# A change to a kernel

A Trainium2 kernel in raw Bass. Each change is traced through the code before it is run; then its result is given, and at the end why.

## The inputs

From the reference program:

~~~python
D_MODEL = 1024
BATCH = 1
SEQ = 512
DEPTH = 1
D_PLE = 256
HEAD_DIM = 64
ROPE_DIM = HEAD_DIM // 4
ROPE_THETA = 500000.0
N_HEADS_A = 8
N_HEADS_B = 8
WIDTH_A = N_HEADS_A * HEAD_DIM
WIDTH_B = N_HEADS_B * HEAD_DIM
N_IDX_HEADS = 8
IDX_DIM = 64
TOPK_MAX = 256
Q_BLOCK = 128
EPS = 1e-6
NEG = -1e30
SPLITS = (WIDTH_A, HEAD_DIM, HEAD_DIM, WIDTH_A,
          N_IDX_HEADS * IDX_DIM, IDX_DIM, N_IDX_HEADS,
          WIDTH_B, WIDTH_B, WIDTH_B, N_HEADS_B, WIDTH_B)
D_IN = sum(SPLITS)
DEPTH_2 = 2
GRID_W = 64
CTX_LEN = 256
D_MIX = D_MODEL
BRANCH_W = D_MIX // 2
A_HEADS = 8
A_QK = BRANCH_W // (2 * A_HEADS)
A_V = 2 * A_QK
CONV_W = 3
C_HEADS = 8
C_HEAD_DIM = BRANCH_W // C_HEADS
NA_KH = 8
NA_KW = 16
D_GROUPS = 8
D_GROUP_W = BRANCH_W // D_GROUPS
ROPE_BASE = 10000.0
N_EVEN = (DEPTH_2 + 1) // 2
N_ODD = DEPTH_2 // 2
EVEN_IN = 8 * BRANCH_W
ODD_IN = 6 * BRANCH_W
_drawn_inputs = setup_inputs
def setup_inputs(seed=0):
    out = dict(first_inputs(seed))
    for name, value in second_inputs(seed + 1).items():
        if name != "x":
            out[name + "_2"] = value
    return out
def setup_inputs(seed=0):
    import zlib
    import numpy as np
    out = dict(_drawn_inputs(seed))
    spreads = {}
    factors = {'g_post': 13.034,
     'g_ple': 17.108,
     'lam_a_2': 64.0,
     'subln_a_2': 34.301,
     'rpb_c_2': 38.17,
     'b_mod_2': 7.485,
     'norm_pre_2': 2.787,
     'norm_post_2': 3.896}
    for name, (base, spread) in spreads.items():
        noise = np.random.default_rng([zlib.crc32(name.encode()), seed]).standard_normal(out[name].shape)
        drawn = base * np.exp(spread * noise) if base else spread * noise
        out[name] = __import__('jax').numpy.asarray(drawn.astype(out[name].dtype))
    for name, factor in factors.items():
        out[name] = (out[name] * factor).astype(out[name].dtype)
    return out
~~~

## The kernel

This version passes the check below. Parts that the changes do not touch are left out, as marked.

~~~python
from contextlib import ExitStack
import numpy as np
import concourse.bass as bass
from concourse import mybir
F32 = mybir.dt.float32
F32R = mybir.dt.float32r
ALU = mybir.AluOpType
ACT = mybir.ActivationFunctionType
AX = mybir.AxisListType
P = 128
S = 512
L = 256
D = 1024
NK = D // P
ST = S // P
# ... lines 16 to 40 left out
NEAR_FROM = (0, 64, 192, 256)
# ... lines 42 to 47 left out
UNITS = {}
_n = 0
for _name, _k in STREAM:
    UNITS[_name] = list(range(_n, _n + _k))
    _n += _k
N_UNITS = _n
GRANULES = []
# ... lines 55 to 62 left out
N_GRANULES = len(GRANULES)
# ... lines 64 to 106 left out
def lay_out(a):
# ... lines 108 to 111 left out
    part = {n: w[:, o[j]:o[j + 1]] for j, n in enumerate(
        ("qa", "ka", "va", "ga", "qi", "ki", "wi", "qb", "kb", "vb", "fb", "gb"))}
# ... lines 114 to 133 left out
    stream = np.zeros((4 * N_GRANULES, P, 512), f)
# ... lines 135 to 144 left out
        stream[places] = chunks[f"mod{l}_{i}"].reshape(NK, P, 512)
    stream = np.ascontiguousarray(
# ... lines 147 to 165 left out
    for t, first in enumerate(NEAR_FROM):
        q, key = place[P * t:P * t + P, None], place[None, first:first + WINDOW]
# ... lines 168 to 181 left out
class Attention:
# ... lines 183 to 188 left out
    def next_preps(self, i):
        length = 4 if self.maps == 2 else 2 * self.tiles
        group, at = divmod(i, length)
        at -= 1 if self.maps == 2 else 2
        return (group + 1, at) if at in (0, 1) and (group + 1) * length < self.steps else None
def build(nc, dram, out):
    with ExitStack() as ctx:
# ... lines 196 to 200 left out
        XH, XL = (sb(n, [P, NK, S], F32R) for n in ("x_high", "x_low"))
        CH, CL = (sb(n, [P, NK, L], F32R) for n in ("ctx_high", "ctx_low"))
# ... lines 203 to 205 left out
        BH, BL = (sb(n, [P, 4, S], F32R) for n in ("b_high", "b_low"))
        B_BOTH = nc.alloc_sbuf_tensor_at("b_both", [P, 8 * S], dtype=F32R, offset=nc.sbuf_base - 4 * 8 * S)
        KH, KL = (sb(n, [P, 4, S + L], F32R) for n in ("k_high", "k_low"))
        QM = sb("q_masked", [P, 4, 2, S], F32R)
        WH, WL = (sb(n, [P, ROOM, 512], F32R) for n in ("w_high", "w_low"))
        RAW = sb("w_raw", [P, 2, 4, 512])
# ... lines 212 to 229 left out
        CHA, CLA = (t[:, :, :].rearrange("p (a two) n -> p a (two n)", two=2) for t in (CH, CL))
# ... lines 231 to 244 left out
        bank_full = [sem(f"bank_full{b}") for b in range(8)]
        bank_free = [sem(f"bank_free{b}") for b in range(8)]
        raw_in = [sem(f"raw_in{s}") for s in range(2)]
        w_hi, w_lo, w_used = sem("w_hi"), sem("w_lo"), sem("w_used")
        named = {}
        def sig(name):
            if name not in named:
                named[name] = sem(name)
            return named[name]
        def tile_in(t):
            return sig(f"x_in{t}" if t < ST else f"ctx_in{t - ST}")
        before, begun, tile_norm = {}, {}, {}
# ... lines 257 to 277 left out
        PLACE, before_in_place = {}, {}
# ... lines 279 to 288 left out
        fills, count, turn = {}, [0] * 8, {}
        unit_done = {}
        fed, ended = {"i": [], "ab": [], "n": [], "e": []}, {}
        closed, closed_at = [], {}
        def filled(eng, key):
            b, n = fills[key]
            eng.wait_ge(bank_full[b], n + 1)
# ... lines 296 to 299 left out
        def frees(ins, key):
            ins.then_inc(bank_free[fills[key][0]], 1)
# ... lines 302 to 318 left out
        PREPS = {}
# ... lines 320 to 329 left out
        def place_before(name, p):
            p, first = p - 4, PREPS["n"] if name == "n" else 0
# ... lines 332 to 437 left out
        N_G = arena(10240, 4, S)
        N_ROW = GROW[:, :, :].rearrange("p a n -> p (a n)")
        N_BROW, N_NROW = (MA[:, 2 * n:2 * n + 2, :].rearrange("p a n -> p (a n)") for n in range(2))
        N_O = arena(8192, ST, D)
        N_X = arena(3072, 3, D)
        gate_row = lambda layer, i: (MROW if layer else GROW)[:, i % 2, :]
        PAIR_BIAS = lambda h: N_B[:, 4 * (h % 2):4 * (h % 2) + 4, :].rearrange("p t n -> p (t n)")
        qm_last = {}
        IDENT_R, CAUSAL_R, HEAD_R = MASKR[:, 0:P], MASKR[:, P:2 * P], MASKR[:, 2 * P:]
        @block.tensor
        def _(pe):
            def open_bank(key, b):
                fills[key] = (b, count[b])
                if count[b]:
                    pe.wait_ge(bank_free[b], count[b])
                if b in tied:
                    pe.wait_ge(*tied.pop(b))
                count[b] += 1
                return BANK[b]
            def open_two(key, b):
                open_bank(key, b)
                if count[b + 1]:
                    pe.wait_ge(bank_free[b + 1], count[b + 1])
                tied[b + 1] = (bank_free[b], count[b])
                return PS[:, 512 * b:512 * b + 1024]
# ... lines 463 to 466 left out
            def next_bank(key):
                n = turn[pool[0]] = turn.get(pool[0], -1) + 1
                return open_bank(key, pool[0][n % len(pool[0])])
            def fills_bank(mm, key):
                mm.then_inc(bank_full[fills[key][0]], 1)
            used, tied, unit_read = [0], {}, set()
            by_k = lambda hi, lo, n: [(hi[:, k, :], lo[:, k, :]) for k in range(n)]
            X, C, B, CA = (by_k(*p) for p in ((XH, XL, NK), (CH, CL, NK), (BH, BL, 4), (CHA, CLA, 4)))
# ... lines 475 to 477 left out
            def tiles(chunk, k, x, c=None, part="xc"):
                units, spec = UNITS[chunk], SPEC[chunk]
                u = units[k]
                pe.wait_ge(w_hi, u + 1)
                pe.wait_ge(w_lo, u + 1)
                wh, wl = PLACE[u]
                mine = [i for i, s in enumerate(spec) if s[0][-1] in part or ("x" in part and s[0][-1] != "c")]
                gives_back = part == "xc" or u in unit_read
                unit_read.add(u)
                for i in mine:
# ... lines 488 to 490 left out
                    first, last = kk == 0, kk == len(units) * len(spec) // n_tiles - 1
                    acc = next_bank(key) if first else BANK[fills[key][0]]
                    hi, lo = (c if kind.endswith("c") else x)[kk]
                    if kind == "fc":
                        one, two = slice(a, a + P), slice(a + P, b)
                        for n, (w, r) in enumerate(((wh, hi), (wh, lo), (wl, hi))):
                            pe.matmul(acc[:, 0:L], w[:, one], r, start=(first and n == 0), stop=False)
                        passes = ((wh[:, two], hi), (wh[:, two], lo), (wl[:, two], hi))
# ... lines 499 to 502 left out
                    else:
                        rows = slice(P * j, P * j + P)
# ... lines 505 to 510 left out
                    if last:
                        fills_bank(mm, key)
                        bk, n = fills[key]
                        if i == mine[-1] and gives_back:
                            unit_done[u] = (bank_full[bk], n + 1)
                    elif i == mine[-1] and gives_back:
                        used[0] += 1
                        mm.then_inc(w_used, 1)
                        unit_done[u] = (w_used, used[0])
                    yield
            def slim(chunk):
                units = UNITS[chunk]
                for part, x in enumerate((X, C)):
                    key = (chunk, part)
                    acc = open_bank(key, 6 + part)
                    for k in range(NK):
                        u = units[k // 4]
                        pe.wait_ge(w_hi, u + 1)
                        pe.wait_ge(w_lo, u + 1)
                        w = slice(P * (k % 4), P * (k % 4) + P)
                        wh, wl = (t[:, w] for t in PLACE[u])
                        hi, lo = x[k]
                        o = acc[:, 0:hi.shape[-1]]
                        for n, (l, r) in enumerate(((wh, hi), (wh, lo), (wl, hi))):
                            mm = pe.matmul(o, l, r, start=k == 0 and n == 0, stop=k == NK - 1 and n == 2)
                        if k == NK - 1:
                            fills_bank(mm, key)
                            closed.append(key)
                            if part:
                                unit_done[u] = (bank_full[fills[key][0]], fills[key][1] + 1)
                        elif part and k == 3:
                            used[0] += 1
                            mm.then_inc(w_used, 1)
                            unit_done[u] = (w_used, used[0])
# ... lines 545 to 548 left out
            def stream(*chunks):
                for chunk in chunks:
                    for k in range(len(UNITS[chunk])):
                        yield from tiles(chunk, k, X)
            def feed(phase, pieces, n):
                before = set(unit_done)
                for _ in range(n):
                    next(pieces, None)
                new = set(unit_done) - before
                fed[phase].append(max(new) if new else (fed[phase] or [-1])[-1])
                for chunk, units in UNITS.items():
                    if units[-1] in new:
                        ended[chunk] = (phase, len(fed[phase]) - 1)
                while closed:
                    closed_at[closed.pop(0)] = (phase, len(fed[phase]) - 1)
            def modulate(layer, i, half):
                g = GRANULE["m", (layer, i), half]
                pe.wait_ge(raw_in[g % 2], 16 * (g // 2 + 1))
                key = (f"mod{layer}_{i}", 0)
                acc = BANK[fills[key][0]] if half else next_bank(key)
                for j in range(4):
                    mm = pe.matmul(acc[32 * j:32 * j + 32, :], MX[:, 4 * half + j, :], RAW[:, g % 2, j, :],
                                   start=half == 0, stop=half == 1)
                if half:
                    fills_bank(mm, key)
                else:
                    mm.then_inc(sig("mod_half"), 1)
            def modulate_whole(layer, i, bank):
                key = (f"mod{layer}_{i}", 0)
                acc = open_bank(key, bank)
                for half in range(2):
                    g = GRANULE["m", (layer, i), half]
                    pe.wait_ge(raw_in[g % 2], 16 * (g // 2 + 1))
                    for j in range(4):
                        mm = pe.matmul(acc[32 * j:32 * j + 32, :], MX[:, 4 * half + j, :], RAW[:, g % 2, j, :],
                                       start=half == 0, stop=half == 1)
                    if not half:
                        mm.then_inc(sig("mod_half"), 1)
                fills_bank(mm, key)
            def turn_row(layer, i, acc):
# ... lines 589 to 592 left out
                fills_bank(mm, ("modT", layer, i))
            def turn_due():
                while due:
                    layer, i = due.pop()
                    turn_row(layer, i, next_bank(("modT", layer, i)))
            def gemm(chunk, x, c=None, ready=None, midway=None, part="xc"):
                n = len(UNITS[chunk])
                for k in range(n):
# ... lines 601 to 604 left out
                        modulate(*GUEST[chunk], int(k > 1))
                    if k == min(3, n - 2):
                        turn_due()
                    if k == 5 and midway:
# ... lines 609 to 642 stand in the diff
                    for t in range(tiles):
                        mm = pe.transpose(acc[:, P * t:P * t + P], src[t][:, P * k:P * k + P], ident)
                    fills_bank(mm, (name, k))
            def turn_pairs(name, src, pairs=range(NK // 2)):
                for p in pairs:
                    acc = next_bank((name, p))
# ... lines 649 to 652 left out
                    fills_bank(mm, (name, p))
            def score_pair(keys, banks, prep, t, kh, kl, more=()):
                pe.wait_ge(sig("qm"), prep + 1)
                qh, ql = (q[:, P * t:P * t + P] for q in query_place(prep))
                accs = [open_bank(key, bank)[:, 0:kh.shape[-1]] for key, bank in zip(keys, banks)]
                passes = [(qh, kh), (ql, kh), (qh, kl)]
                for n, (q, k) in enumerate(passes):
                    for hh, acc in enumerate(accs):
                        rows = half_of(hh)
                        mm = pe.matmul(acc, q[rows, :], k[rows, :], start=n == 0, stop=not more and n == 2)
                        if not more and n == 2:
                            fills_bank(mm, keys[hh])
                qm_last[prep] = keys[-1]
                return accs
            pe.wait_ge(sig("ident_in"), 16)
            accs = [next_bank(("xT", k)) for k in range(NK)]
            for t in range(ST):
                pe.wait_ge(sig("xn"), t + 1)
                for k in range(NK):
                    mm = pe.transpose(accs[k][:, P * t:P * t + P], A_X[:, t, P * k:P * k + P], ident)
                    if t == ST - 1:
                        fills_bank(mm, ("xT", k))
            gemm("keys", X, ready=turned("xT"))
            gemm("qi", X)
            unit("qa", 0, X)
            unit("qa", 1, X)
# ... lines 679 to 681 left out
            acc = next_bank(("vw", 0))
            for t in range(ST):
                mm = pe.transpose(acc[:, P * t:P * t + P], A_KF[:, 1, P * t:P * t + P], ident)
            fills_bank(mm, ("vw", 0))
            pool[0] = ALL
            for k in range(2, NK):
                unit("qa", k, X)
            pe.wait_ge(sig("ki_split"), 2)
            pool[0] = UPPER
            pieces, n_pieces = stream("qb", "kb"), 2 * 4 * NK
            for first in range(0, len(INDEX), 4):
                for i in (first, first + 2):
# ... lines 694 to 707 left out
            def score_both(s):
# ... lines 709 to 721 left out
                accs = score_pair(keys, (s % 4, s % 4 + 1), prep_of(name, pr), t, kh, kl, more=name == "b")
                if name == "b":
                    for hh, acc in enumerate(accs):
                        rows, head = slice(64 * hh, 64 * hh + 40), 2 * pr + hh
                        pe.matmul(acc, HEAD_R[rows, head:head + 1].broadcast_to((40, P)), CT[rows, 0:w],
                                  start=False, stop=False)
                    for hh, acc in enumerate(accs):
                        fills_bank(pe.matmul(acc[:, P * t:w], IDENT_R, CAUSAL_R, start=False, stop=True), keys[hh])
            def turn_both(s):
# ... lines 731 to 733 left out
                acc = open_bank(key, 4 + i % 2)
                for kt in range(ATT[name].tile(i) + 1):
                    mm = pe.transpose(acc[:, P * kt:P * kt + P], A_P[:, i % 4, P * kt:P * kt + P], ident)
                fills_bank(mm, key)
            def values_both(n):
# ... lines 739 to 743 left out
                acc = open_bank(key, 5)
                for duo in (d - 1, d):
# ... lines 746 to 748 left out
                    own = slice(P * (duo % 2), P * (duo % 2) + P)
# ... lines 750 to 755 left out
                fills_bank(mm, key)
            pool[0] = LAST
            pieces = stream(*NARROW)
# ... lines 759 to 769 left out
            gemm("mb0", X)
            gemm("mb1", X)
# ... lines 772 to 774 left out
            def turn_input(k):
                if k == 3:
                    pe.wait_ge(sig("p_in"), 16 * ST)
                    turns("pT", ST, M_PIN, range(2))
# ... lines 779 to 785 stand in the diff
                def ready(k):
                    if k in (1, 2):
                        pool[0] = turning
                        turns(name, ST, src, range(2 * k + 2, 2 * k + 4))
                        pool[0] = summing
                    done(k)
# ... lines 792 to 796 left out
            gemm("pg0", X, ready=behind("x1T", rows_of(M_X), (4, 5), pool[0], turned("x1T")))
# ... lines 798 to 806 left out
            by_tiles("pg1", X, last_pair)
            def gate_rows(layer, parts=(4, 5)):
                for i in parts:
                    consumed(pe, (f"mod{layer}_{i}", 0))
                    for v in range(2 - layer):
                        key = ("modG", layer, i, v)
                        acc = next_bank(key)
                        fills_bank(pe.matmul(acc[:, :], SEL[:, 2 + P * v:2 + P * v + P], gate_row(layer, i),
                                             start=True, stop=True), key)
            pe.wait_ge(sig("cT_lo"), NK // 2)
            pool[0] = (5, 7)
            for k in range(NK):
                unit("e_q", k, X, C, "c")
            pool[0] = (4, 6)
            for k in range(4):
                unit("e_k", k, X, C, "c")
# ... lines 823 to 826 left out
            for k in range(4, NK):
                unit("e_k", k, X, C, "c")
            pool[0] = (5, 7, 1, 2)
            gemm("e_q", X, C, ready=behind("x2T", G_XN, (3, 0), pool[0], split("x2T_lo")), part="x")
            pool[0] = (3, 0, 4, 6)
            gemm("e_k", X, C, part="x")
            for k in range(NK):
                pool[0] = (5, 7, 1, 2, 4, 6)
                unit("e_v", k, X, C)
            pool[0] = ALL
            def score_even(s):
                x, pr, t, hh = EVEN[s]
                w, head, c = keys_of(s), 2 * pr + hh, P * t if x else S + P * t
                for kind in "kq":
# ... lines 841 to 847 stand in the diff
                        mm = pe.matmul(acc[:, c0:c1], q, k[:, c0:c1], start=True, stop=True)
                    fills_bank(mm, key)
            def turn_even(s, c):
                pe.wait_ge(sig("e_p"), s + 1)
                key = ("e", "T", s, c)
                acc = open_bank(key, 4)
                for kt in range(c, min(keys_of(s) // P, c + 4)):
                    mm = pe.transpose(acc[:, P * (kt - c):P * (kt - c) + P], map_place(s, 0)[:, P * kt:P * kt + P], ident)
                fills_bank(mm, key)
            def values_even(d):
# ... lines 858 to 865 left out
                acc = open_bank(key, 5)
# ... lines 867 to 871 left out
                fills_bank(mm, key)
            pieces, n = (piece for chunk in SLIM for piece in slim(chunk)), len(EVEN)
            for s in range(n):
# ... lines 875 to 885 left out
                if s in TURN_AFTER:
                    turn_row(*TURN_AFTER[s], open_bank(("modT", *TURN_AFTER[s]), 5))
            pool[0] = APART_E
            turn_even(n - 3, 0)
            unit("gc", 0, X, C)
            turn_even(n - 3, 4)
            unit("gc", 1, X, C)
            turn_even(n - 2, 0)
            values_even(n // 2 - 2)
            unit("gc", 2, X, C)
            turn_even(n - 2, 4)
            unit("gc", 3, X, C)
            turn_even(n - 1, 0)
            unit("gc", 4, X, C)
            turn_even(n - 1, 4)
            for k in range(5, NK):
                unit("gc", k, X, C)
                if k == 5:
                    values_even(n // 2 - 1)
                if k >= 5:
                    for i in range(2 * (k - 5), 2 * (k - 5) + 2):
                        pe.wait_ge(sig("sq"), i + 1)
                        key = ("ms", SIX[i])
                        acc = open_bank(key, 4 + i % 2)
                        fills_bank(pe.matmul(acc[:, :], square("ones_blk"), E_SQ[:, SIX[i], :], start=True, stop=True), key)
            pool[0] = GATED
            for _ in zip(tiles("e_ga", 0, X, C), tiles("e_ga", 1, X, C)):
# ... lines 913 to 916 left out
            for k in range(2, NK):
                unit("e_ga", k, X, C)
                if k == 4:
                    pool[0] = MEANS
                    gate_rows(0, (5,))
                    pool[0] = GATED
            mixed = [(BH[:, k, :], BL[:, k, :]) for k in range(4)] + X[:4]
            mixed_c = [(KH[:, k, 0:L], KL[:, k, 0:L]) for k in range(4)] + C[:4]
# ... lines 925 to 931 stand in the diff
            pool[0] = (5, 4)
            for k in range(4):
                unit("eo1", k, mixed, mixed_c, "c")
            pe.wait_ge(sig("x3n"), ST)
# ... lines 936 to 938 left out
            for k in range(4, NK):
                unit("eo1", k, mixed, mixed_c, "c")
# ... lines 941 to 946 left out
            gemm("n_q", X, ready=behind("x3T", G_X3N, (2, 6), pool[0], split("x3T_lo")), midway=turn_context)
            pe.wait_ge(sig("c3T_lo"), NK // 2)
            pool[0] = (5, 4, 2, 6, 3, 7, 0)
            gemm("n_k", X, C)
            pool[0] = (1, 5, 4, 2, 6, 3)
            gemm("n_v", X, C)
# ... lines 953 to 955 left out
            def score_near(d):
# ... lines 957 to 959 left out
                accs = [open_bank(key, 2 * (d % 2) + hh) for hh, key in enumerate(keys)]
                qh, ql = (q[:, P * t:P * t + P] for q in query_place(prep_of("n", pr)))
                first = NEAR_FROM[t]
                parts = ((slice(0, WINDOW), slice(first, first + WINDOW)), (slice(WINDOW, WINDOW + L), slice(S, S + L)))
                for out, of in parts:
                    kh, kl = KH[:, pr, of], KL[:, pr, of]
                    for n, (q, k) in enumerate(((qh, kh), (ql, kh), (qh, kl))):
                        for hh, acc in enumerate(accs):
                            rows = half_of(hh)
                            mm = pe.matmul(acc[:, out], q[rows, :], k[rows, :], start=n == 0, stop=n == 2)
                            if out.start and n == 2:
                                fills_bank(mm, keys[hh])
# ... lines 972 to 975 left out
            def turn_near(s):
                pe.wait_ge(sig("n_p"), s + 1)
                key, p = ("n", "T", s), N_P[s % 4]
                acc = open_bank(key, 4)
                for n in range(4):
                    mm = pe.transpose(acc[:, P * n:P * n + P], p[:, P * n:P * n + P], ident)
                fills_bank(mm, key)
            def values_near(d):
# ... lines 984 to 992 left out
                acc = open_bank(key, 5)
                for n, v in enumerate(near_values(t)):
# ... lines 995 to 998 left out
                fills_bank(mm, key)
            pool[0] = LAST
            steps = ATT["n"].steps
            pieces, n_pieces, n_feeds = stream("gn0", "gn1", "gd0", "gd1"), 4 * 4 * 4, steps + 2
# ... lines 1003 to 1012 left out
            gemm("ud", X)
            gate_rows(1)
            gemm("dft", B, ready=turned("ud"))
            for j in range(4):
                consumed(pe, ("dft", j))
                acc = next_bank(("fmix", j))
                pe.matmul(acc[:, 0:HALF + 1], square("dft_c"), N_F[:, j, 0:HALF + 1], start=True, stop=True)
                fills_bank(pe.matmul(acc[:, HALF + 1:S], square("dft_s"), N_F[:, j, HALF + 1:S], start=True, stop=True),
# ... lines 1021 to 1037 stand in the diff
        def _(pool):
# ... lines 1039 to 1045 stand in the diff
                                       PLACE[u][0].bitcast(F32), ALU.subtract).then_inc(w_lo, 1)
            def low_query(name, pr):
                p = prep_of(name, pr)
                high, out = query_place(p)
                pool.wait_ge(sig("qm_hi"), p + 1)
# ... lines 1051 to 1057 left out
            for s in range(len(BOTH)):
                if s % 8 == 2 and s // 8 < 7:
                    group = s // 8 + 1
                    low_query("ab"[group // 4], group % 4)
# ... lines 1062 to 1085 left out
        columns_of = lambda rows, t: rows.rearrange("(r c) n -> c r n", c=COLUMNS)[16 * t:16 * t + 16]
        @block.sync
        def _(sp):
            for t in range(ST):
                sp.dma_start(A_X[:, t, :], dram["x"][P * t:P * t + P, :]).then_inc(sig(f"x_in{t}"), 16)
            def stacked(kind, head):
# ... lines 1092 to 1094 left out
                for m in range(2):
                    for n, part in enumerate(parts):
# ... lines 1097 to 1102 left out
            def stacks(step):
                if step < 0:
                    consumed(sp, ("e_k", 4))
                    sp.wait_ge(sig("ke_lo"), 1)
                    sp.wait_ge(sig("q_low"), 1)
# ... lines 1108 to 1111 left out
                if step == 1:
                    consumed(sp, ("e_k", 5))
                    sp.wait_ge(sig("ke_lo"), 4)
                    sp.wait_ge(sig("q_low"), 4)
# ... lines 1116 to 1120 left out
                if step == PAIR_STEPS + 1:
# ... lines 1122 to 1124 left out
                    for hh in range(2):
                        sp.wait_ge(sig(f"k_stacked{hh}"), 96 * 3)
                    stacked("q", 5)
                if step == 2 * PAIR_STEPS - 1:
                    for hh in range(2):
                        sp.wait_ge(sig(f"q_stacked{hh}"), 96 * 3)
# ... lines 1131 to 1133 left out
            def swap(chunk, src, out):
                for at in (0, 64):
                    for a, b in ((0, 8), (8, 0)):
                        sp.dma_start(out[at + a:at + a + 8], src[at + b:at + b + 8]).then_inc(sig(f"{chunk}_swapped"), 16)
            STACK_STEPS = (-1, 1, PAIR_STEPS - 2, PAIR_STEPS + 1, 2 * PAIR_STEPS - 1)
            made = 0
            def split_in(u):
                if u <= UNITS["ub_0"][-1]:
                    return 0
                return min([f // 2 + 1 for f, last in enumerate(fed["e"]) if last + ROOM >= u], default=len(EVEN))
# ... lines 1144 to 1147 left out
            for g in range(N_GRANULES):
# ... lines 1149 to 1152 left out
                if g == 2:
                    sp.dma_start(SQC[:, 1:, :], dram["squares"][1:].rearrange("a p n -> p a n")).then_inc(sig("consts_in"), 16)
                    sp.dma_start(SEL[:, :], dram["sel"]).then_inc(sig("consts_in"), 16)
                    sp.dma_start(LAM[:, :], dram["lam"].broadcast_to((P, P))).then_inc(sig("consts_in"), 16)
                    sp.dma_start(TAB[:, :, :], dram["tables"][0:2].rearrange("a p n -> p a n")).then_inc(sig("tab_a_in"), 16)
                if g == granule_of(UNITS["qi"][0]) + 2:
                    sp.wait_ge(sig("swap_clear"), 1)
                    consumed(sp, ("keys", 0))
                    swap("keys", A_KF[:, 0, :], K_SWAPPED)
                if g == granule_of(UNITS["qa"][0]) + 2:
                    sp.wait_ge(sig("ct_hi"), 2)
                    sp.wait_ge(sig("ct_lo"), 2)
                    for j in range(4):
                        consumed(sp, ("qi", j))
                    swap("qi", A_QI, A_SWAPPED)
                if g == granule_of(UNITS["qb"][0]) + 2:
                    sp.wait_ge(sig("rope_a_out"), 5)
                    for j in range(4):
                        consumed(sp, ("qa", j))
                    swap("qa", A_QA, A_SWAPPED)
                if g >= 2 and GRANULES[g - 2][0] == "w":
                    done = 4 * (GRANULES[g - 2][1] + 1)
                    sp.wait_ge(w_hi, done)
                    sp.wait_ge(w_lo, done)
                elif g >= 2:
                    _, mod, half = GRANULES[g - 2]
                    if half:
# ... lines 1180 to 1185 stand in the diff
                for c in range(2 if t < ST - 1 else 1):
                    part = slice(512 * c, 512 * c + 512)
                    sp.wait_ge(sig("x4"), 2 * t + c + 1)
                    sp.dma_start(columns_of(out, t)[:, :, part], N_O[:, t, part]).then_inc(sig("stored"), 16)
        scr = lambda c, n=1: SM[:, c:c + n]
        @block.scalar
        def _(act):
            at = [0]
            def high(upto):
# ... lines 1195 to 1201 stand in the diff
                    act.copy(PLACE[u][0], RAW[:, g % 2, u % 4, :]).then_inc(w_hi, 1)
                    at[0] += 1
            def ahead(chunk):
                high(UNITS[chunk][-1] + ROOM - 1)
            def link(ins):
# ... lines 1207 to 1210 left out
            def rms(name, n, src, ready, junk, c=SSQ, each=False):
                squares_summed, b = stage("squares_summed", name, n)
                for t in range(n):
# ... lines 1214 to 1217 left out
                    if each:
                        root_made, r = stage("root_made", name, n)
                        act.wait_ge(squares_summed, b + t + 1)
                        act.activation(scr(c + t), scr(c + t), ACT.Sqrt, bias=col("eps"), scale=1.0 / D)\
# ... lines 1222 to 1226 left out
                act.activation(scr(c, n), scr(c, n), ACT.Sqrt, bias=col("eps"), scale=1.0 / D)\
                   .then_inc(root_made, 1)
            def norm_tile(name, t, src, c):
# ... lines 1230 to 1232 left out
                act.activation(scr(c + t), scr(c + t), ACT.Sqrt, bias=col("eps"), scale=1.0 / D)\
# ... lines 1234 to 1261 left out
            act.dma_start(COLS[:, :], dram["cols"]).then_inc(sig("cols_in"), 16)
            act.dma_start(ident, dram["squares"][0]).then_inc(sig("ident_in"), 16)
# ... lines 1264 to 1296 left out
            for c, q, scale in (("qi", A_QI, 1.0), ("qa", A_QA, -0.125)):
# ... lines 1298 to 1304 left out
                if c == "qi":
                    high(UNITS["qa"][5])
                    act.wait_ge(sig("rope_a_out"), 1)
                    for i, own in KEY_HALVES:
                        for rows in (own, half_of(1) if own == half_of(0) else half_of(0)):
                            act.copy(BH[rows, i, :], A_KF[own, 0, :]).then_inc(sig("ki_hi"), 1)
# ... lines 1311 to 1388 left out
            for s in range(len(BOTH) + 5):
# ... lines 1390 to 1400 left out
                if s % 8 == 1 and s // 8 < 7:
                    group = s // 8 + 1
                    (prep_a if group < 4 else prep_b)(group % 4)
            for t in range(ST):
                act.dma_start(M_PIN[t], dram["p"][P * t:P * t + P, :]).then_inc(sig("p_in"), 16)
# ... lines 1406 to 1442 left out
            high(UNITS["wo1"][3])
            act.wait_ge(sig("mrg_lo"), 8)
            for t in range(ST):
                act.dma_start(M_X[:, t, :], dram["x"][P * t:P * t + P, :]).then_inc(sig(f"x_in{t}"), 16)
            for r, v in enumerate((M_GPOST, M_GPLE)):
                act.dma_start(v, dram["rows"][r:r + 1, :].broadcast_to((P, D))).then_inc(sig("norm_rows_in"), 16)
            high(UNITS["wo1"][6])
# ... lines 1450 to 1452 left out
            high(UNITS["wo1"][-1])
            for t in range(ST):
                consumed(act, ("wo0", t))
                consumed(act, ("wo1", t))
# ... lines 1457 to 1459 left out
            for c in range(2):
                if c:
                    act.wait_ge(sig("x1"), ST)
                    for t in range(LT):
                        act.dma_start(G_CX[:, t, :], dram["ctx"][P * t:P * t + P, :]).then_inc(sig(f"ctx_in{t}"), 16)
# ... lines 1465 to 1468 left out
            for k in range(NK):
# ... lines 1470 to 1474 left out
            def affine_pairs(name):
                for p in range(NK // 2):
# ... lines 1477 to 1490 left out
            high(UNITS["pg1"][-1])
            affine_pairs("cT")
            for t in range(ST):
# ... lines 1494 to 1499 stand in the diff
                act.wait_ge(sig("ge"), 5 + t)
                norm_tile("e", t, M_E[t], 4)
            high(UNITS["e_k"][5])
# ... lines 1503 to 1507 left out
            def affine_split(name, halfway):
                for k in range(NK):
# ... lines 1510 to 1513 left out
            for t in range(ST):
                act.dma_start(dram["x2"][P * t:P * t + P, :], M_X[:, t, :]).then_inc(sig("x2_out"), 16)
            act.dma_start(TAB[:, :, :], dram["tables"][2:4].rearrange("a p n -> p a n")).then_inc(sig("tab_e_in"), 16)
# ... lines 1517 to 1542 left out
            def exps_even(s, m):
# ... lines 1544 to 1549 left out
                b = fills[key][0]
# ... lines 1551 to 1604 left out
            act.dma_start(E_BROW, dram["rows"][4:5, :].broadcast_to((P, D))).then_inc(sig("gate_rows0_in"), 16)
            act.dma_start(E_NROW, dram["rows"][2:3, :].broadcast_to((P, D))).then_inc(sig("gate_rows0_in"), 16)
# ... lines 1607 to 1651 left out
            def x3_ready(t):
                act.wait_ge(sig("x3"), t + 1)
                act.dma_start(dram["x3"][P * t:P * t + P, :], E_O[:, t, :]).then_inc(sig("x3_out"), 16)
# ... lines 1655 to 1680 left out
            for h in range(2):
                act.dma_start(PAIR_BIAS(h), dram["bias"][h]).then_inc(sig(f"bias_in{h}"), 16)
# ... lines 1683 to 1687 left out
            for i in range(6):
                ps = filled(act, ("n_k", i))
                p = 2 * (i - 4)
                hi, k = (KH[:, i, 0:S], ps) if i < 4 else (KH[:, p:p + 2, S:S + L], pair(ps))
                act.copy(hi, k).then_inc(sig("nk_hi"), 1)
# ... lines 1693 to 1701 left out
            def exps_n(i, t):
# ... lines 1703 to 1707 left out
                if t == ST - 1 and i // (2 * ST) + 1 < HEADS // 2:
                    h = 2 * (i // (2 * ST)) + hh
                    act.dma_start(PAIR_BIAS(h), dram["bias"][h + 2]).then_inc(sig(f"bias_in{hh}"), 16)
# ... lines 1711 to 1761 left out
            act.dma_start(N_BROW, dram["rows"][5:6, :].broadcast_to((P, D))).then_inc(sig("gate_rows1_in"), 16)
            act.dma_start(N_NROW, dram["rows"][3:4, :].broadcast_to((P, D))).then_inc(sig("gate_rows1_in"), 16)
# ... lines 1764 to 1781 left out
            for t in range(3):
                act.dma_start(N_X[:, t, :], columns_of(dram["x3"], t)).then_inc(sig(f"x_in{t}"), 16)
            act.dma_start(N_QT[:, 0:2, :].rearrange("p a n -> p (a n)"), columns_of(dram["x3"], 3)).then_inc(sig("x_in3"), 16)
            high(UNITS["oo1"][-1])
# ... lines 1786 to 1790 left out
            act.activation(scr(95), scr(95), ACT.Sqrt)
            for t in range(ST):
                ps = filled(act, ("oo1", t))
                act.activation(M_JUNK[:, 0:512], ps[:, :], ACT.Square, accum_out=scr(8 + t)).then_inc(sig("out_squared"), 1)
                act.wait_ge(sig("out_squared"), ST + t + 1)
# ... lines 1796 to 1802 stand in the diff
            def link(ins):
                dve_step[0] += 1
                ins.then_inc(sig("dve_step"), 1)
                dve.wait_ge(sig("dve_step"), dve_step[0])
# ... lines 1807 to 1835 left out
            def low(out, x, hi, hi_name, n):
                dve.wait_ge(sig(hi_name), n)
                return dve.tensor_tensor(out, x, hi.bitcast(F32), ALU.subtract)
# ... lines 1839 to 1847 left out
            for k in range(NK):
# ... lines 1849 to 1860 left out
            dve.tensor_reduce(scr(80, 2), lam4[:, :, 0, :], AX.X, ALU.add).then_inc(sig("lam_dot"), 1)
# ... lines 1862 to 2045 left out
            for c, name, q, g, hi, lo in (("ga", "oa", A_QA, GA, BH, BL), ("gb", "ob", A_QB, GB, CHA, CLA)):
# ... lines 2047 to 2051 left out
                for j in range(4):
                    dve.wait_ge(sig(f"{name}_g"), j + 1)
                    low(lo[:, j, :], q[:, j, :], hi[:, j, :], f"{name}_hi", j + 1).then_inc(sig(f"{name}_lo"), 1)
# ... lines 2055 to 2077 left out
                frees(dve.tensor_copy(M_O[:, t, 512:1024], ps[:, :]), ("wo1", t))
# ... lines 2079 to 2376 left out
INPUTS = ("stream", "x", "ctx", "p", "cols", "rows", "squares", "tables", "sel", "lam", "bias")
def kernel(**inputs):
# ... lines 2379 to 2382 left out
    dram = {n: nc.dram_tensor(n, arrays[n].shape, F32, kind="ExternalInput").ap() for n in INPUTS}
    for n in ("x2", "x3"):
        dram[n] = nc.dram_tensor(n + "_kept", (S, D), F32, kind="Internal").ap()
# ... lines 2386 to 2389 left out
~~~

## The check

Each version is built for the chip and then run in the instruction-level simulator with its race detector on. The run must end, and the outputs must be finite and agree with the reference within bounds. A version can fail by a data race, a semaphore race, a deadlock, NaN or inf, wrong values, a read of memory that it has not written, or a refusal by the build. The simulator fills memory that was never written with NaN and refuses most reads of bytes that still belong to an earlier tile.

## Change 1, to the kernel above

~~~diff
--- before.py
+++ after.py
@@ -609,34 +609,36 @@
                         midway()
                 if chunk in GUEST and GUEST[chunk][1] < 4:
                     due.append(GUEST[chunk])
-            def by_tiles(chunk, x, after=None, gives_back=True):
+            def by_tiles(chunk, x, after=None, gives_back=True, together=1):
                 units = UNITS[chunk]
-                for t in range(ST):
-                    rows = slice(P * t, P * t + P)
-                    acc = next_bank((chunk, t))
-                    ks = [*range(4, NK), *range(4)] if t == ST - 1 else range(NK)
+                for first in [0, *range(together, ST)]:
+                    group = range(together) if first == 0 else (first,)
+                    accs = {t: next_bank((chunk, t)) for t in group}
+                    ks = [*range(4, NK), *range(4)] if ST - 1 in group else range(NK)
                     for k in ks:
                         u = units[k]
-                        if t == 0:
+                        if first == 0:
                             pe.wait_ge(w_hi, u + 1)
                             pe.wait_ge(w_lo, u + 1)
                             unit_read.add(u)
                         (hi, lo), (wh, wl) = x[k], PLACE[u]
-                        for n, (l, w) in enumerate(((hi, wh), (hi, wl), (lo, wh))):
-                            mm = pe.matmul(acc[:, :], l[:, rows], w, start=k == ks[0] and n == 0,
-                                           stop=k == ks[-1] and n == 2)
-                        if k == ks[-1]:
-                            fills_bank(mm, (chunk, t))
-                            bk, n = fills[chunk, t]
-                            done = (bank_full[bk], n + 1)
-                        elif t == ST - 1 and gives_back:
-                            used[0] += 1
-                            mm.then_inc(w_used, 1)
-                            done = (w_used, used[0])
-                        if t == ST - 1 and gives_back:
-                            unit_done[u] = done
+                        for t in group:
+                            rows = slice(P * t, P * t + P)
+                            for n, (l, w) in enumerate(((hi, wh), (hi, wl), (lo, wh))):
+                                mm = pe.matmul(accs[t][:, :], l[:, rows], w, start=k == ks[0] and n == 0,
+                                               stop=k == ks[-1] and n == 2)
+                            if k == ks[-1]:
+                                fills_bank(mm, (chunk, t))
+                                bk, n = fills[chunk, t]
+                                done = (bank_full[bk], n + 1)
+                            elif t == ST - 1 and gives_back:
+                                used[0] += 1
+                                mm.then_inc(w_used, 1)
+                                done = (w_used, used[0])
+                            if t == ST - 1 and gives_back:
+                                unit_done[u] = done
                     if after:
-                        after(t)
+                        after(first)
             def turns(name, tiles, src, ks):
                 for k in ks:
                     acc = next_bank((name, k))
@@ -779,7 +781,7 @@
                     turn[ALL] -= 2
             gemm("bb1", CA, ready=turn_input)
             gemm("wo0", X, ready=split("mrg_lo"))
-            by_tiles("wo1", X)
+            by_tiles("wo1", X, together=2)
             gemm("ple0", B, ready=turned("pT"))
             gemm("ple1", B)
             def behind(name, src, turning, summing, done):
@@ -841,7 +843,7 @@
                     pe.wait_ge(sig(f"{kind}_stacked{hh}"), 96 * (pr + 1))
                 for m in range(2):
                     key = ("e", "S", s, m)
-                    acc = (open_two if x else open_bank)(key, 2 * m)
+                    acc = open_two(key, 2 * m) if x else open_bank(key, 2 * m + s % 2)
                     q, k = stack("q", head, m)[0:96, c:c + P], stack("k", head, m)[0:96]
                     for c0 in range(0, w, 512):
                         c1 = min(c0 + 512, w)
@@ -925,7 +927,7 @@
             pool[0] = (3, 7, 4, 5, 6)
             gemm("eo0", mixed, mixed_c, ready=lambda k: pe.wait_ge(sig("mix_lo"), 3 * (k // 2) + 3), part="x")
             pool[0] = (0, 1, 2, 6, 4)
-            by_tiles("eo1", mixed, lambda t: turn_due(), gives_back=False)
+            by_tiles("eo1", mixed, lambda t: turn_due(), gives_back=False, together=2)
             pool[0] = (3, 7)
             for k in range(NK):
                 unit("eo0", k, mixed, mixed_c, "c")
@@ -1021,17 +1023,7 @@
                            ("fmix", j))
             mixed = [(KH[:, k, 0:S], KL[:, k, 0:S]) for k in range(4)] + X[4:]
             gemm("oo0", mixed, ready=split("nix_lo"))
-            for t in range(ST):
-                rows = slice(P * t, P * t + P)
-                acc = next_bank(("oo1", t))
-                for k, u in enumerate(UNITS["oo1"]):
-                    if t == 0:
-                        pe.wait_ge(w_hi, u + 1)
-                        pe.wait_ge(w_lo, u + 1)
-                    (hi, lo), (wh, wl) = mixed[k], PLACE[u]
-                    for n, (l, w) in enumerate(((hi, wh), (hi, wl), (lo, wh))):
-                        mm = pe.matmul(acc[:, :], l[:, rows], w, start=k == 0 and n == 0, stop=k == NK - 1 and n == 2)
-                fills_bank(mm, ("oo1", t))
+            by_tiles("oo1", mixed, gives_back=False, together=2)
         SSQ, NEGMAX, ROWSUM, RINV, TOP8 = 0, 16, 24, 32, 40
         QUERIES = {"a": A_QA, "b": A_QB, "n": N_QT}
         @block.gpsimd
@@ -1039,7 +1031,9 @@
             def low_weights(first, last):
                 for u in range(first, last + 1):
                     g = granule_of(u)
-                    if u % 4 == 0:
+                    if u == 0:
+                        pool.wait_ge(sig("stored"), 16)
+                    elif u % 4 == 0 or u == 1:
                         pool.wait_ge(raw_in[g % 2], 16 * (g // 2 + 1))
                     pool.wait_ge(w_hi, u + 1)
                     pool.tensor_tensor(PLACE[u][1], RAW[:, g % 2, u % 4, :],
@@ -1180,6 +1174,11 @@
                         filled(sp, ("mod%d_%d" % mod, 0))
                     else:
                         sp.wait_ge(sig("mod_half"), MODS.index(mod) + 1)
+                if g == 0:
+                    sp.dma_start(RAW[:, 0, 0, :], dram["stream"][0][:, 0:512]).then_inc(sig("stored"), 16)
+                    sp.dma_start(RAW[:, 0, 1:4, :].rearrange("p a n -> p (a n)"),
+                                 dram["stream"][0][:, 512:]).then_inc(raw_in[0], 16)
+                    continue
                 sp.dma_start(RAW[:, g % 2, :, :].rearrange("p a n -> p (a n)"),
                              dram["stream"][g]).then_inc(raw_in[g % 2], 16)
             for t in range(ST):
@@ -1195,7 +1194,9 @@
                 while at[0] <= min(upto, N_UNITS - 1):
                     u = at[0]
                     g = granule_of(u)
-                    if u % 4 == 0:
+                    if u == 0:
+                        act.wait_ge(sig("stored"), 16)
+                    elif u % 4 == 0 or u == 1:
                         act.wait_ge(raw_in[g % 2], 16 * (g // 2 + 1))
                     if before_in_place[u] is not None:
                         act.wait_ge(*unit_done[before_in_place[u]])
@@ -1494,6 +1495,7 @@
                 if t == 3:
                     high(UNITS["e_k"][0])
                 gate_out(4 + t)
+                act.activation(scr(95), scr(95), ACT.Sqrt)
                 if t:
                     x2_squared(t - 1)
                 high(UNITS["e_q"][min(3 * t + 1, 7)] if t < 3 else UNITS["e_k"][3])
@@ -1796,7 +1798,7 @@
                 act.activation(scr(8 + t), scr(8 + t), ACT.Sqrt, bias=scr(SSQ + t), scale=1.0 / D).then_inc(sig("out_root"), 1)
             act.wait_ge(sig("x4"), 2 * ST)
             act.dma_start(columns_of(out, ST - 1)[:, :, 512:], N_O[:, ST - 1, 512:]).then_inc(sig("stored"), 16)
-            act.wait_ge(sig("stored"), 2 * 16 * ST)
+            act.wait_ge(sig("stored"), 16 + 2 * 16 * ST)
         @block.vector
         def _(dve):
             dve_step = [0]
~~~

### Trace

**Step 1. Hunks in order.**
1. `by_tiles` gains `together=1`. The first `together` tiles share one walk over k, with banks from `next_bank`; `after` is called with `first`.
2. `wo1` uses `together=2`.
3. `score_even`: context steps open bank `2 * m + s % 2` instead of `2 * m`.
4. `eo1` uses `together=2`, with `turn_due` as `after`.
5. `oo1` goes through `by_tiles`, replacing its own loop.
6. Pool `low_weights`: unit 0 waits for `stored` 16, unit 1 for `raw_in`.
7. SP: granule 0 is split into two DMAs, on `stored` and `raw_in[0]`.
8. Act `high`: the same waits as hunk 6.
9. Act: a Sqrt in place on `scr(95)`, four trips.
10. The last wait becomes `16 + 2 * 16 * ST`.

**Step 2. `by_tiles` by hand.** With `together=1`, `[0, *range(1, 4)]` is 0,1,2,3 and each group has one tile, as before. With 2 the list is 0,2,3: the first group is tiles 0 and 1, then 2, then 3, so all four tiles appear once. For tiles 0 and 1, `ks` is 0..7. At k=0 each bank gets `start` on its n=0 matmul only, and at k=7 `stop` on n=2. Tile 3 walks 4..7,0..3, starting at k=4 and stopping at k=3.

Could two open groups erase each other's bits? The Trainium skill's PSUM page limits a `first_mm` clear to one 2 KiB bank and the written quadrants. `accs` holds two `next_bank` results, which are different banks in any pool of more than one, so the sums stay apart. Each group fills through `fills_bank(mm, (chunk, t))` on its own last matmul.

**Step 3. Weight release.** Are weights given back early? `unit_done[u] = done` stays under `t == ST - 1`, and tile 3 is alone in its group. For k=4..7,0,1,2 it increments `w_used`, and for k=3 it records `bank_full`. These are the old values in the old order. The weight waits run for `first == 0`, covering u before either tile reads it; later tiles follow on the same queue. All eight units already had to be resident, since tile 0 read them all before tile 3 returned any.

**Step 4. Opening tile 1's bank earlier.** Can PE wait for a bank whose release depends on tile 0? For `eo1` the pool is (0,1,2,6,4). Assuming a first use of that tuple, tiles 0 and 1 now take 0 and 1, a due turn takes 2, and tiles 2 and 3 take 6 and 4. Previously the turn took 1 and tile 1 took 2. Banks 0, 1, 2 are outside the `eo0` pool (3,7,4,5,6), so their holders predate `eo0`, whose `ready` waits on `mix_lo`. Consumers look up `fills[key]`, so the swapped numbers follow. The turn is issued after two tiles instead of one, but neither tile's matmuls wait for it.

For `wo1`, the preceding `wo0` waits through `split("mrg_lo")`, and the `wo1` copies free by tile. For `oo1`, `oo0` waits through `split("nix_lo")`. The pools for both are in left-out lines, as is the consumer order; nothing printed makes an older holder's release depend on tile 0.

**Step 5. The `oo1` replacement.** The removed loop waited on `w_hi` and `w_lo` at t=0, and the new one does so at `first == 0`. It read `mixed[k]`, and `x=mixed` is passed. `gives_back=False` leaves `unit_done` and `w_used` untouched, as in the old loop. Only tile 3's summation order differs, which is fp32 rounding. The keys `("oo1", t)` match the Act loop.

**Step 6. Odd score banks.** Take an image step that fills bank 0 with `open_two`: it sets `tied[1] = (bank_free[0], count[0])`. If an odd context step follows, `open_bank(key, 1)` waits for `bank_free[1]` where count is nonzero, then pops the tie and waits until bank 0's pair is freed. That covers the upper half of the image scores. In the other direction, after a context fill of bank 1, a later `open_two` waits `bank_free[b + 1]` at `count[b + 1]`. m=1 does the same with banks 2 and 3.

Do other fills in this loop use 1 or 3? Turns use 4, values 5, `slim` 6 and 7, and `turn_row` 5. The reader prints `b = fills[key][0]`, so it finds the moved bank, and `frees` increments that key's own semaphore. The rest of the reader is left out. With w no greater than 512 for context, the output remains one bank, as the old `open_bank` already required.

**Step 7. Split load.** RAW is `[P, 2, 4, 512]`. The first DMA writes `[P, 512]` from stream columns 0:512, and the second writes 1:4, three rows of 512, contiguous, from 512:2048. The two tile the granule. `raw_in[0]` still gains 16 for granule 0, so granule 2 still means 32.

Act and Pool wait for `stored` at unit 0 and `raw_in[0] >= 16` at unit 1; units 2 and 3 follow on those queues. Could a consumer see partial data? The DMA page says only the full 16 proves landing, and each of these DMAs has its own semaphore here. Granule 2 reuses slot 0 after `w_hi` and `w_lo` reach 4, if granule 0 is weights; the granule list is left out. The `continue` skips only the ordinary load.

**Step 8. Reuse of `stored`.** Can another increment meet the wait for 16? Output stores follow `sp.wait_ge(sig("x4"), ...)`, at the end of the dataflow that needs unit 0 through `w_hi` and `w_lo`. Both early waits therefore finished before any output store is issued. Counting the end: SP issues 2+2+2+1 = 7 stores and Act one, making 8 × 16 = 128, plus 16 for the load = 144. The constant is 16 + 128 = 144, the complete total, so it proves every store.

**Step 9. Sqrt on `scr(95)`.** It is an SBUF fp32 column, legal for this engine. Is it written beforehand? Its first writer is left out; the passing code reads the same column at the end, but the printed lines do not date the initial write. That is the open point.

Between trips, does trip 1 read trip 0's write unordered? `norm_tile("e", t, ...)` runs in between on Act. Its printed Sqrt works in place on an accumulated sum; the wait before it is left out, but `rms` shows the pattern of waiting on its own square's increment. The Trainium skill calls this queue strict FIFO, so a wait on a later Act instruction's completion also covers the scratch write. The value itself feeds no result, and repeated roots of a nonnegative finite value remain finite.

**Step 10. Weighing.** No printed line yields a certain fault. The riskiest new accesses are unit 0's read of RAW, closed by the wait on `stored` at 16, and the odd-bank context scores, closed by `tied.pop(b)` and `bank_free[b + 1]`. The remaining doubt is the early initialisation and same-engine ordering of `scr(95)`, and unseen pools for the early bank openings. The forecast is that the run ends with agreeing outputs.

Verdict before the run: it passes the check (chance of passing: 80 in 100).

### Result

The version passed the check. It also gave the right result on a Trainium2 chip.

## Why change 1 passed

A near version failed with a semaphore race:

~~~text
SemaphoreRace: Pool (I-8998) waits for semaphore $116 raw_in0 >= 16, which can be met by SP (I-9804) (incremented it to 16) and also by SP (I-9807) (incremented it to 64): on hardware the wait may pass after either.
~~~

From that version to this one (the hunks that bear on the fault; 2 others are left out):

~~~diff
--- before.py
+++ after.py
@@ -443,5 +443,4 @@
         gate_row = lambda layer, i: (MROW if layer else GROW)[:, i % 2, :]
         PAIR_BIAS = lambda h: N_B[:, 4 * (h % 2):4 * (h % 2) + 4, :].rearrange("p t n -> p (t n)")
-        landed = lambda g, part=3: 16 * (part + 1) if g == 0 else 16 * (g // 2 + (1 if g % 2 else 4))
         qm_last = {}
         IDENT_R, CAUSAL_R, HEAD_R = MASKR[:, 0:P], MASKR[:, P:2 * P], MASKR[:, 2 * P:]
@@ -1033,6 +1032,8 @@
                 for u in range(first, last + 1):
                     g = granule_of(u)
-                    if u % 4 == 0 or g == 0:
-                        pool.wait_ge(raw_in[g % 2], landed(g, u % 4))
+                    if u == 0:
+                        pool.wait_ge(sig("stored"), 16)
+                    elif u % 4 == 0 or u == 1:
+                        pool.wait_ge(raw_in[g % 2], 16 * (g // 2 + 1))
                     pool.wait_ge(w_hi, u + 1)
                     pool.tensor_tensor(PLACE[u][1], RAW[:, g % 2, u % 4, :],
@@ -1175,6 +1176,7 @@
                         sp.wait_ge(sig("mod_half"), MODS.index(mod) + 1)
                 if g == 0:
-                    for n in range(4):
-                        sp.dma_start(RAW[:, 0, n, :], dram["stream"][0][:, 512 * n:512 * n + 512]).then_inc(raw_in[0], 16)
+                    sp.dma_start(RAW[:, 0, 0, :], dram["stream"][0][:, 0:512]).then_inc(sig("stored"), 16)
+                    sp.dma_start(RAW[:, 0, 1:4, :].rearrange("p a n -> p (a n)"),
+                                 dram["stream"][0][:, 512:]).then_inc(raw_in[0], 16)
                     continue
                 sp.dma_start(RAW[:, g % 2, :, :].rearrange("p a n -> p (a n)"),
@@ -1193,6 +1195,8 @@
                     u = at[0]
                     g = granule_of(u)
-                    if u % 4 == 0 or g == 0:
-                        act.wait_ge(raw_in[g % 2], landed(g, u % 4))
+                    if u == 0:
+                        act.wait_ge(sig("stored"), 16)
+                    elif u % 4 == 0 or u == 1:
+                        act.wait_ge(raw_in[g % 2], 16 * (g // 2 + 1))
                     if before_in_place[u] is not None:
                         act.wait_ge(*unit_done[before_in_place[u]])
@@ -1795,5 +1799,5 @@
             act.wait_ge(sig("x4"), 2 * ST)
             act.dma_start(columns_of(out, ST - 1)[:, :, 512:], N_O[:, ST - 1, 512:]).then_inc(sig("stored"), 16)
-            act.wait_ge(sig("stored"), 2 * 16 * ST)
+            act.wait_ge(sig("stored"), 16 + 2 * 16 * ST)
         @block.vector
         def _(dve):
~~~

The most breakable place is granule 0's split load: two DMAs are in flight, and a consumer must know that its own part landed. The near version issued four DMAs, each `.then_inc(raw_in[0], 16)`, and waited through `landed(g, u % 4)` for 16, 32, 48 and 64. The message gives the rule: Pool's wait for `raw_in0 >= 16` can be met by SP I-9804 (to 16) and also by I-9807 (to 64). The Trainium skill's DMA page agrees: completion is not FIFO per issuing engine, and DMAs in flight sharing one semaphore can fill an earlier count; its advice is one semaphore per in-flight slot.

Here the first quarter increments `sig("stored")` and the other three quarters, as one DMA, increment `raw_in[0]`. Unit 0 waits `pool.wait_ge(sig("stored"), 16)`, unit 1 waits `raw_in` at 16, and the Act queue does the same. Each count therefore has one source. The output stores that also use `stored` wait for `x4`, which needs the weights first, and the last wait becomes `16 + 2 * 16 * ST` = 144: the load plus eight stores.

The trace in hindsight. Step 7 decided it by noting that each of the two DMAs has its own semaphore; step 8 closed the reuse of `stored`, and its 7 + 1 stores and 144 recount correctly. Step 4 rests on assumed first use of the pool tuple, a single due turn and left-out pools. Step 6's list of fills omits that part of the score loop is left out. Step 9 leaves the first writer of `scr(95)` unseen and guesses the wait in `norm_tile`. The pass settles, for the checker, that those openings end and that the column is written before the read; the chip's right result shows no visible harm there.

To carry over. When one load is split into several DMAs in flight, check that every increment a partial wait does not count is ordered after that wait or after the increments it counts, and recount every later total on any semaphore that is borrowed.
